# A change to a kernel

A Trainium2 kernel in raw Bass. Each change is traced through the code before it is run; then its result is given, and at the end why.

## The inputs

From the reference program:

~~~python
D_MODEL = 1024
BATCH = 1
SEQ = 256
DEPTH = 1
MIX_WIDTH = D_MODEL
PLE_DIM = 256
DA_WIDTH = MIX_WIDTH // 2
DA_HEADS = 4
DA_V_DIM = DA_WIDTH // DA_HEADS
DA_HEAD_DIM = DA_V_DIM // 2
ROT_DIM = DA_HEAD_DIM // 4
ROPE_THETA = 500000.0
Q_BLOCK = 128
HG_WIDTH = MIX_WIDTH - DA_WIDTH
HG_HEADS = 4
HG_KEY_DIM = HG_WIDTH // HG_HEADS
HG_VAL_DIM = HG_WIDTH // HG_HEADS
CHUNK = 64
D_FF = 2816
CONV_WIDTH = 3
EPS = 1e-6
IN_SPLIT_SIZES = (
    DA_HEADS * 2 * DA_HEAD_DIM,
    DA_HEADS * 2 * DA_HEAD_DIM,
    DA_HEADS * DA_V_DIM,
    HG_HEADS * HG_KEY_DIM,
    HG_HEADS * HG_KEY_DIM,
    HG_HEADS * HG_KEY_DIM,
    HG_HEADS * HG_VAL_DIM,
    HG_HEADS * HG_VAL_DIM,
)
IN_COLS = sum(IN_SPLIT_SIZES)
IN_SPLIT_POINTS = tuple(int(c) for c in np.cumsum(IN_SPLIT_SIZES)[:-1])
HEAD_DIM = 64
FOX_HEADS = 8
DSA_HEADS = 8
IDX_HEADS = 8
IDX_DIM = 32
TOPK_MAX = 256
ROPE_FRACTION = 4
N_SUBLAYERS = 3
NORM_EPS = 1e-6
FOX_WIDTH = FOX_HEADS * HEAD_DIM
def setup_inputs(seed=0):
    out = dict(first_inputs(seed))
    for name, value in second_inputs(seed + 1).items():
        if name != "x":
            out[name + "_2"] = value
    return out
def setup_inputs(seed=0):
    import zlib
    import numpy as np
    out = dict(_drawn_inputs(seed))
    spreads = {}
    factors = {'lam_q1': 8.0,
     'lam_k2': 2.871,
     'hg_lb_gamma': 3.599,
     'hg_norm_g': 2.838,
     'ffn_conv_b': 5.91,
     'norm_ple_g': 7.328,
     'ada_b_2': 3.561,
     'norm_g_2': 4.03,
     'fox_f_bias_2': 64.0,
     'fox_qk_g_2': 8.0,
     'dsa_qk_g_2': 8.0}
    for name, (base, spread) in spreads.items():
        noise = np.random.default_rng([zlib.crc32(name.encode()), seed]).standard_normal(out[name].shape)
        drawn = base * np.exp(spread * noise) if base else spread * noise
        out[name] = jnp.asarray(drawn.astype(out[name].dtype))
    for name, factor in factors.items():
        out[name] = (out[name] * factor).astype(out[name].dtype)
    return out
~~~

## The kernel

This version passes the check below. Parts that the changes do not touch are left out, as marked.

~~~python
from contextlib import ExitStack
import numpy as np
import concourse.bass as bass
from concourse import mybir
ALU = mybir.AluOpType
ACT = mybir.ActivationFunctionType
F32 = mybir.dt.float32
F32R = mybir.dt.float32r
I32 = mybir.dt.int32
BF16 = mybir.dt.bfloat16
AXX = mybir.AxisListType.X
P = 128
S = 256
TT = S // P
D = 1024
KT = D // P
FF = 2816
FSTEP = FF // 256
# ... lines 19 to 28 left out
THETA = 500000.0
IN1, OUT1, FFN1, PLE, PGATE = 0, 16, 20, 53, 54
FFN2, IN2, BRANCH, OUT2, FFN3, CHUNKS = 58, 91, 110, 114, 118, 151
RING = 3
# ... lines 33 to 42 left out
FOX = 8
MISC_AT = [3, 2]
NORM_AT = [j for j, (what, c) in enumerate(IN2_COLS) if what in ("fq", "fk", "dq") or (what, c) == ("misc", 0)]
# ... lines 46 to 65 left out
def constants():
# ... lines 67 to 87 left out
    part("fold")[p, p % 32] = 1.0
    f_a = np.float32(THETA) ** (-np.arange(8, dtype=np.float32) / np.float32(8))
    f_i = np.float32(THETA) ** (-np.arange(0, 8, 2, dtype=np.float32) / np.float32(8))
    for m in range(P):
        if m % 64 < 16:
            part("freq")[m, 0] = f_a[m % 8]
# ... lines 94 to 96 left out
def two_blocks(nc, A, out):
    with ExitStack() as ctx:
        def sb(name, shape, dt=F32):
            return ctx.enter_context(nc.sbuf_tensor(name, [P] + shape, dt))
# ... lines 101 to 103 left out
        def sem(name):
            if name not in sems:
                sems[name] = ctx.enter_context(nc.semaphore(name))
            return sems[name]
        raw = [sb(f"raw{r}", [2048]) for r in range(RING)]
        whi = [sb(f"whi{r}", [2048], F32R) for r in range(RING)]
# ... lines 110 to 117 stand in the diff
        pTl = sb("pTl", [2, S], F32R)
        con = sb("con", [CONST_N])
        trig = sb("trig", [3, 2, S])
        colsA = sb("colsA", [NROW_A])
        colsB = sb("colsB", [NROW_B])
        modT = sb("modT", [72])
        gain2 = sb("gain2", [24])
        small = sb("small", [64])
        gain0 = sb("gain0", [8])
        ones1k = sb("ones1k", [P])
        ones128 = sb("ones128", [P])
        ones = sb("ones", [P])
        rootv = sb("rootv", [S])
        rstd = sb("rstd", [S])
        nb = sb("nb", [KT, S])
        SCR = 14400
        zeros = sb("zeros", [P], BF16)
        negid = sb("negid", [P])
        ksum = sb("ksum", [4, S])[:, :, :]
        scr = sb("scr", [SCR])
# ... lines 138 to 153 left out
        psX = ps("psX", [4, 512])
        psW = psX[:, 0:3, :]
        SC_BANK = [psX[:, 2, :], psA[:, 1, :]]
        PT_BANK = {"fox": [psA[:, 0, :]], "dsa": [psA[:, 0, :], psX[:, 3, :]]}
        psS = psX[:, 3, :]
# ... lines 159 to 161 left out
        def cst(name, n=None):
            at = CONST_AT[name]
            return con[:, at:at + (n or dict(CONST)[name])]
# ... lines 165 to 168 left out
        def colB(name, k=0, n=1):
            return colsB[:, COL_B[name] + k:COL_B[name] + k + n]
# ... lines 171 to 206 left out
        da_w = [at_qk[1][:, 1024 + 512 * i:1536 + 512 * i].rearrange("p (k q) -> p k q", k=2) for i in range(2)]
        da_d = [hq_flat[:, 256 * i:256 * i + 256].rearrange("p (m q) -> p m q", m=2) for i in range(3)]
        rot1 = adacc[:, :]
        hn_sq = at_qk[0].rearrange("p (h s) -> p h s", h=8)[:, 0:4]
        hn_rt = at_qk[0].rearrange("p (h s) -> p h s", h=8)[:, 4:8]
# ... lines 212 to 217 stand in the diff
        gsq = take(KT, P)
        xrow = nb2.rearrange("p k s -> p (k s)").rearrange("p (t d) -> p t d", t=TT)
        grow = gsq.rearrange("p k s -> p (k s)")
        gdiag = f_s
        ada_t, ada_parts = take(512), take(4 * 72)
# ... lines 223 to 238 left out
        ikb = ksum
# ... lines 240 to 246 left out
        def chunk_src(w, c0, cols=256):
            return w.rearrange("(k p) n -> p k n", p=P)[:, :, c0:c0 + cols]
        def kview(buf, k):
            return buf[:, :].rearrange("p (k n) -> p k n", k=k)
        @block.sync
        def _(sp):
            def load(b, srcs, i=0):
                if b >= RING:
                    sp.wait_ge(sem("lo_ready"), b - 2 + 3 * i)
                for n, (dst, src) in enumerate(srcs):
                    sp.dma_start(dst, src).then_inc(sem(f"raw{b % 3}"), 16)
# ... lines 258 to 285 left out
            for table, at, dst in ((ROWS_A, COL_A, rowsA), (ROWS_B, COL_B, rowsB)):
                for name, cnt in table:
                    if name in rows:
                        sp.dma_start(dst[at[name]:at[name] + cnt, :], rows[name]).then_inc(small_load, 16)
# ... lines 290 to 302 left out
            for j in range(3, 16):
                what, c0 = IN1_COLS[j]
                if what in ("hv", "dv"):
                    half, c0 = j % 2, c0 - 256 * (j % 2)
# ... lines 307 to 312 left out
            def ada(u, tile, r=0, cols=256, k0=0, ks=KT):
                if not (isinstance(u, int) and u == 0):
                    sp.wait_ge(sem(f"ada{r}_used"), u)
                c0 = P * tile
                c = slice(c0, c0 + cols) if isinstance(c0, int) else bass.ds(c0, cols)
                sp.dma_start(kview(adar[r], ks), adaw[:, k0:k0 + ks, c]).then_inc(sem(f"ada{r}_loaded"), 16)
# ... lines 319 to 324 left out
            def ffn(b, w1, w3, w2, piece, peel):
# ... lines 326 to 333 left out
                def step(i, more=True):
                    for n, chunk in enumerate((coldyn(b + 2, w1, 256 * i + 256), coldyn(b + 3, w3, 256 * i + 256),
                                               rows2(b + 4, w2, 256 * i))):
                        load(b + 2 + n, chunk, i)
                        if more:
                            piece(i, n)
# ... lines 340 to 394 left out
        def _(act):
# ... lines 396 to 402 left out
                    act.wait_ge(sem("wt_used"), b - 2 + 3 * i)
# ... lines 404 to 410 left out
            def norm(m, need, shift, meanwhile=None, first=0):
# ... lines 412 to 417 left out
                if m == 3:
                    a_.activation(rootv[:, :], psW[:, 2, 0:S], ACT.Ln, bias=eps2).then_inc(sem("ln_done"), 1)
                else:
                    a_.activation(rootv[:, :], psS[:, 0:S], ACT.Ln, bias=eps).then_inc(sem("ln_done"), 1)
                act.wait_ge(sem("ln_done"), m + 1)
                a_.activation(rstd[:, :], rootv[:, :], ACT.Exp, scale=-0.5).then_inc(sem("root_ready"), 1)
                for k in range(KT):
                    act.wait_ge(sem("hs_ready"), KT * m + k + 1)
                    a_.activation(hh[:, k, :], nb[:, k, :], ACT.Identity,
                                  bias=shift(k)).then_inc(sem("hhi_ready"), 1)
                if m == 3:
                    act.wait_ge(sem("mean1_ready"), 1)
                    a_.activation(rootv[:, :], psS[:, 0:S], ACT.Ln, bias=eps).then_inc(sem("final_ln"), 1)
                    act.wait_ge(sem("final_ln"), 1)
                    a_.activation(rootv[:, :], rootv[:, :], ACT.Exp, scale=-0.5).then_inc(sem("final_ready"), 1)
# ... lines 433 to 441 left out
            a_.copy(pTh[:, :, :], psA[:, 3, :].rearrange("p (k s) -> p k s", k=2)).then_inc(sem("p_hi"), 1)
# ... lines 443 to 448 left out
            def place(n):
                act.wait_ge(sem("lev_mm"), n + 1)
                for t in range(TT):
                    src = psA[:, 2 * (n % 2) + t, :].rearrange("p (h s) -> p h s", h=4)
# ... lines 453 to 459 left out
            for j, (what, c0) in enumerate(IN1_COLS[:BESIDE1]):
                if j not in (0, 4):
                    hi(IN1 + j + 2)
                bank = psW[:, j % 3, :]
# ... lines 464 to 467 left out
                if j != 12:
                    act.wait_ge(sem("wt_used"), IN1 + j + 1)
# ... lines 470 to 473 left out
                elif what == "g":
                    a_.copy(gT[:, half:half + 2, :], two).then_inc(sem("in1_read_act"), 1)
                elif what == "hq":
                    a_.copy(hqT[:, half:half + 2, :], two).then_inc(sem("in1_read_act"), 1)
                elif what == "dq":
                    a_.activation(qT[:, half:half + 2, :], two, ACT.Copy, scale=0.125).then_inc(sem("in1_read_act"), 1)
                elif what == "dk":
                    a_.copy(kT[:, half:half + 2, :], two).then_inc(sem("in1_read_act"), 1)
                elif j == 13:
                    for t in range(2):
                        a_.copy(hvt[:, t, :], psW[:, t, :]).then_inc(sem("in1_read_act"), 1)
# ... lines 485 to 492 left out
                if j == 7:
                    a_.preload_act_table_set("silu_and_others")
                    act.wait_ge(sem("in1_read_act"), 8)
                    a_.activation(gT, gT, ACT.Silu).then_inc(sem("g_ready"), 1)
                    a_.activation(condT, colB("c", 0, 8), ACT.Silu).then_inc(sem("cond_ready"), 1)
# ... lines 498 to 520 left out
            def norm_hi(tag, step):
                for half in range(2):
                    act.wait_ge(sem(f"{tag}_of"), half + 1)
                    at = step + 2 * half
                    a_.copy(oh[:, at:at + 2, :], hn_of[:, 2 * half:2 * half + 2, :]).then_inc(sem(f"{tag}_ohi"), 1)
# ... lines 526 to 543 left out
            act.wait_ge(sem("wt_used"), IN1 + 16)
            for t in range(2):
                a_.copy(dvt[:, t, :], psX[:, t, :]).then_inc(sem("in1_read_act"), 1)
# ... lines 547 to 551 left out
            norm_root("hg", lambda half: psX[:, half, :])
# ... lines 553 to 570 left out
            def gate_rows():
                for half in range(2):
                    act.wait_ge(sem("gate_rows"), half + 1)
                    a_.copy(grow[:, 512 * half:512 * half + 512], psX[:, 2 + half, :]).then_inc(sem("gate_rows_set"), 1)
            def ffn(b, f, before_last=None):
                def gate(i):
# ... lines 577 to 592 stand in the diff
                        hi(b + 7, i)
                        return
                    hi(b + 6, i)
                    hi(b + 7, i)
                    act.wait_ge(sem("wt_used"), b + 5 + 3 * i)
                    hidden_hi(i + 1)
# ... lines 599 to 605 stand in the diff
                with act.Fori(0, FSTEP - 2) as i:
                    step(i)
                step(FSTEP - 2)
                if before_last:
                    before_last()
            norm(1, need_pairs(X_OUT1), lambda k: zero, None, 6)
            a_.preload_act_table(ACT.Gelu)
# ... lines 613 to 615 left out
            for j in range(4):
# ... lines 617 to 620 left out
                if j == 3:
                    act.wait_ge(sem("pg_half"), 1)
                    a_.activation(f_s[:, 1, 0:S], psW[:, 0, 0:S], ACT.Sigmoid).then_inc(sem("pg_sig"), 1)
                    squares(3, range(4, 6), need_pairs(X_PGATE))
                act.wait_ge(sem("wt_used"), PGATE + j + 1)
                if j == 3:
                    a_.activation(f_s[:, 1, S:2 * S], psW[:, 1, 0:S], ACT.Sigmoid).then_inc(sem("pg_sig"), 1)
                else:
                    a_.activation(f_s[:, j % 2, :], psW[:, j % 3, :], ACT.Sigmoid).then_inc(sem("pg_sig"), 1)
            norm(3, need_pairs(X_PGATE), lambda k: modT[:, k:k + 1], None, 6)
            a_.preload_act_table(ACT.Silu)
            ffn(FFN2, 1)
            norm(4, lambda k: X_FFN2 + k + 1, lambda k: modT[:, 24 + k:25 + k])
            def head_rms(n):
# ... lines 635 to 639 left out
                a_.activation(m_rt[:, 0:w], psS[:, 0:w], ACT.Ln, bias=eps).then_inc(sem("m_ln"), 1)
                act.wait_ge(sem("m_ln"), n + 1)
                a_.activation(m_rt[:, 0:w], m_rt[:, 0:w], ACT.Exp, scale=-0.5).then_inc(sem("m_root"), 1)
            def evict(j):
                what, c0 = IN2_COLS[j]
                act.wait_ge(sem("wt_used"), IN2 + j + 1)
                bank = psX[:, (j % 3 if j < FOX else (j - FOX) % 2), :]
                two = bank.rearrange("p (a s) -> p a s", a=2)
                if j in NORM_AT:
# ... lines 649 to 651 left out
                    if what == "misc":
                        a_.copy(ikT, bank[:, 256:512]).then_inc(sem("misc_act"), 1)
                    a_.activation(m_sq[:, 0:w], bank[:, 0:w], ACT.Square).then_inc(sem("m_sq"), 1)
                    if what == "dq":
                        half = 2 * (NORM_AT.index(j) - 5)
                        a_.copy(dqT[:, half:half + 2, :], two).then_inc(sem("in2_read_act"), 1)
                elif what == "misc":
                    a_.copy(mcT, bank[:, 0:S]).then_inc(sem("in2_read_act"), 1)
                elif what == "iq":
                    a_.copy(iqT, two).then_inc(sem("in2_read_act"), 1)
                elif what == "fv":
                    a_.copy(fvt[:, :, c0 - 1024:c0 - 768], two).then_inc(sem("in2_read_act"), 1)
                else:
# ... lines 665 to 669 left out
                    a_.copy((gaS if what == "ga" else gbS)[:, k:k + 2, :], two).then_inc(sem("in2_read_act"), 1)
            for j in range(FOX):
# ... lines 672 to 675 left out
                if j == 3:
                    act.wait_ge(sem("mc_tr"), 1)
                    tok = psS[:, 0:S].rearrange("p (t c) -> p t c", t=2)
                    a_.copy(iwt, tok[:, :, 32:40]).then_inc(sem("misc_act"), 1)
                    a_.copy(dvt2, tok[:, :, 64:128]).then_inc(sem("misc_act"), 1)
# ... lines 681 to 694 left out
            def head_copy(tag, h):
# ... lines 696 to 698 left out
                a_.copy(m_w[h % 2], PT_BANK[tag][h % len(PT_BANK[tag])][:, 0:384]).then_inc(sem(f"{tag}_wt"), 1)
            def heads_out(tag, base):
                for c in range(2):
                    act.wait_ge(sem(f"{tag}_pv"), 4 * c + 4)
                    dst = slice(4 * base + 2 * c, 4 * base + 2 * c + 2)
                    a_.copy(oh[:, dst, :], psA[:, 2 + c, :].rearrange("p (a s) -> p a s", a=2)).then_inc(sem(f"{tag}_ohi"), 1)
            def relu_dots(i):
                act.wait_ge(sem("ix_dots"), i + 1)
                a_.activation(relu[i], psS[:, 0:512], ACT.Relu, scale=32 ** -0.5).then_inc(sem("ix_relu"), 1)
# ... lines 708 to 742 left out
            for c in range(2):
                hi(BRANCH + 2 * c + 2)
                hi(BRANCH + 2 * c + 3)
                for t in range(2):
                    act.wait_ge(sem("mg_ready"), 2 * c + t + 1)
                    k = 4 * c + 2 * t
                    a_.copy(hh[:, k:k + 2, :], mg).then_inc(sem("mg_hi"), 1)
# ... lines 750 to 753 left out
            norm(5, lambda k: X_OUT2 + k + 1, lambda k: modT[:, 48 + k:49 + k], None, 4)
            a_.preload_act_table(ACT.Silu)
            act.wait_ge(sem("x_rows"), 1)
            for t in range(TT):
                a_.copy(xrow[:, t, :], psA[:, 2 * t:2 * t + 2, :].rearrange("p a b -> p (a b)")).then_inc(sem("x_rows_set"), 1)
            ffn(FFN3, 2, gate_rows)
        @block.vector
        def _(dve):
            v_ = nc.vector
            chain = [0, 0, 0]
            def link(ins):
                chain[0] += 1
                ins.then_inc(sem("dve_link"), 1)
                dve.wait_ge(sem("dve_link"), chain[0] + chain[1] * chain[2])
            def lo(b, i=0):
                if isinstance(i, int) and b + 3 * i >= CHUNKS:
                    return
                if b == HI_POOL:
                    dve.wait_ge(sem("hi_pool"), 1)
                else:
                    dve.wait_ge(sem("hi_ready"), b + 3 * i + (1 if b < HI_POOL else 0))
                v_.tensor_tensor(wlo[b % 3][:, :], raw[b % 3][:, :], whi[b % 3][:, :].bitcast(F32),
# ... lines 776 to 782 stand in the diff
            def norm(m, gain, shift, between=None):
                dve.wait_ge(sem("root_ready"), m + 1)
                def low(k):
                    dve.wait_ge(sem("hhi_ready"), KT * m + k + 1)
                    v_.scalar_tensor_tensor(hl[:, k, :], nb[:, k, :], shift(k), hh[:, k, :].bitcast(F32),
                                            ALU.add, ALU.subtract).then_inc(sem("hlo_ready"), 1)
# ... lines 789 to 809 left out
            v_.tensor_copy(gain0[:, :], psW[:, 0, 0:8]).then_inc(sem("gain_set"), 1)
# ... lines 811 to 815 left out
            v_.tensor_copy(colsB[:, :], psS[:, P:P + NROW_B]).then_inc(sem("cols_ready"), 1)
# ... lines 817 to 831 left out
            v_.tensor_scalar(omlb, lb, -1.0, 1.0, ALU.mult, ALU.add).then_inc(sem("lb_ready"), 1)
# ... lines 833 to 835 left out
            def angles(part):
                magic = 12582912.0
                c1 = 6.28125
# ... lines 839 to 865 left out
            def diffs(n):
# ... lines 867 to 877 left out
                B = LEVELS[n - 1]
# ... lines 879 to 883 left out
                nb_ = P // B
# ... lines 885 to 895 left out
            def place(n):
                dve.wait_ge(sem("lev_mm"), n + 1)
                dve.wait_ge(sem("lev_placed"), n)
                for t in range(TT):
                    src = psA[:, 2 * (n % 2) + t, :].rearrange("p (h s) -> p h s", h=4)
# ... lines 901 to 926 left out
            for j, (what, c0) in enumerate(IN1_COLS[:BESIDE1]):
# ... lines 928 to 931 left out
                if j == 2:
                    angles(3)
                    for i in range(2):
                        v_.tensor_tensor_reduce(lamp[:, i, :], lamr[:, 2 * i, :], lamr[:, 2 * i + 1, :], 1.0, 0.0,
                                                ALU.mult, ALU.add, lamt[:, i:i + 1]).then_inc(sem("lam_ready"), 1)
# ... lines 937 to 1026 left out
            for j in range(4):
                if j:
                    lo(OUT1 + j + 2)
                if j < 3:
                    dve.wait_ge(sem("wt_used"), OUT1 + j + 1)
                    x = xT[:, 2 * j:2 * j + 2, :]
                    v_.tensor_tensor(x, x, psW[:, j % 3, :].rearrange("p (a s) -> p a s", a=2), ALU.add).then_inc(sem("x_ready"), 1)
            dve.wait_ge(sem("out1_half"), 1)
            v_.tensor_tensor(xT[:, 6, :], xT[:, 6, :], psW[:, 0, 0:S], ALU.add).then_inc(sem("x_ready"), 1)
            dve.wait_ge(sem("wt_used"), OUT1 + 4)
            v_.tensor_tensor(xT[:, 7, :], xT[:, 7, :], psW[:, 1, 0:S], ALU.add).then_inc(sem("x_ready"), 1)
            gatep = psW[:, 0, :].rearrange("p (a s) -> p a s", a=2)
            upp = psW[:, 1, :].rearrange("p (a s) -> p a s", a=2)
            def conv(f, nb_, i, first):
                dve.wait_ge(sem("wt_used"), nb_ + 1 + 3 * i)
                if first:
                    dve.wait_ge(sem("ge_ready"), FSTEP * f + i + first)
                for t in range(2):
                    def tap(j):
                        if isinstance(i, int):
                            return colsA[:, 22 * j + 2 * (i + first) + t:22 * j + 2 * (i + first) + t + 1]
                        return colsA[:, bass.ds(2 * i + (22 * j + 2 * first + t), 1)]
                    ft = f_t[:, t, :]
                    link(v_.tensor_scalar(ft, gatep[:, t, :], tap(1), tap(3), ALU.mult, ALU.add))
# ... lines 1051 to 1056 stand in the diff
                    dve.wait_ge(sem("ada0_used"), u + 1)
                elif isinstance(u, int) and u == 0:
                    dve.wait_ge(sem("cond_ready"), 1)
                w, acc = kview(adar[r], ks), adacc[:, 0:2048 // ks]
                for k in range(ks):
                    c = condT[:, 4 * r + k:4 * r + k + 1]
                    if r == 0 and k == 0:
                        ins = v_.tensor_scalar(acc, w[:, k, :], c, None, ALU.mult)
                    else:
                        ins = v_.scalar_tensor_tensor(acc, w[:, k, :], c, acc, ALU.mult, ALU.add)
# ... lines 1067 to 1069 left out
                if r or ks == KT:
                    n = 2048 // ks
                    dve.wait_ge(sem(f"ada{r}_used"), (group if r else u) + 1)
                    link(v_.transpose(ada_t[:, 0:n], acc))
                    c0 = 88 + 16 * group if r else 8 * u + (88 if isinstance(u, int) and u >= 2 * FSTEP else 0)
                    dst = ada_parts[:, c0:c0 + n // 32] if isinstance(c0, int) else ada_parts[:, bass.ds(c0, n // 32)]
                    v_.tensor_reduce(dst, ada_t[:, 0:n].rearrange("p (b k) -> p b k", k=32), AXX, ALU.add).then_inc(sem("ada_part"), 1)
            def hidden(f, nb_, i, first):
                dve.wait_ge(sem("wt_used"), nb_ + 1 + 3 * i)
# ... lines 1079 to 1085 stand in the diff
                v_.tensor_tensor(ol[:, q:q + 2, :], f_a, oh[:, q:q + 2, :].bitcast(F32), ALU.subtract).then_inc(sem("flo_ready"), 1)
            def piece(f, i, part):
                if f == 0 and part:
                    ada_piece(i + 1)
                if f == 1:
                    ada_piece(i + 1 + FSTEP, part, 4, i + 1)
                if f == 2 and part and isinstance(i, int) and i + 1 < ADA_TAIL:
# ... lines 1093 to 1100 stand in the diff
                if last:
                    hidden_lo(f, i, 1, 2)
                    piece(f, i, 1)
                lo(b + 6, i)
                if not last:
                    piece(f, i, 1)
                    lo(b + 7, i)
                    hidden_lo(f, i, 1)
            def half_gate(f):
                modulation(f + 1, MOD_AT[f], MOD_AT[f + 1])
                g = modT[:, 48 * f - 32:48 * f - 24]
                link(v_.tensor_scalar(g, g, 0.5, None, ALU.mult))
            def rows_out():
                dve.wait_ge(sem("gate_rows_set"), 2)
                dve.wait_ge(sem("x_rows_set"), 2)
                for g in range(4):
                    half = slice(512 * (g % 2), 512 * (g % 2) + 512)
                    dve.wait_ge(sem("rows_done"), g + 1)
                    link(v_.tensor_tensor(part_sum[:, g, :], psA[:, g, :], grow[:, half], ALU.mult))
                    y = xrow[:, g // 2, half]
# ... lines 1121 to 1128 stand in the diff
                piece(f, -1, 1)
                lo(b + 4)
                hidden_lo(f, 0, 0)
# ... lines 1132 to 1150 stand in the diff
                    gains(2)
                if f == 2:
                    rows_out()
                    return
                for k in range(KT):
                    if k < KT - 1:
                        dve.wait_ge(sem("acc_done"), (KT - 1) * f + k + 1)
                    else:
                        dve.wait_ge(sem("wt_used"), b + 33)
                    if gate is None:
                        ins = v_.tensor_tensor(xT[:, k, :], xT[:, k, :], acc(k), ALU.add)
                    else:
                        ins = v_.scalar_tensor_tensor(xT[:, k, :], acc(k), gate(k), xT[:, k, :], ALU.mult, ALU.add)
# ... lines 1164 to 1173 left out
            link(v_.tensor_scalar(gain_s, gain_s, eps, 1.0 / D, ALU.add, ALU.mult))
            for k in range(KT):
                v_.tensor_scalar(gsq[:, k, :], ones[:, :], gain_s[:, k:k + 1], None, ALU.mult).then_inc(sem("gsq_ready"), 1)
            for j in range(4):
                lo(PGATE + j + 2)
                dve.wait_ge(sem("pg_sig"), j + 1)
                dve.wait_ge(sem("wt_used"), PLE + 1)
                if j == 3:
                    for t in range(2):
# ... lines 1183 to 1185 left out
                        v_.tensor_tensor(xT[:, 6 + t, :], xT[:, 6 + t, :], sg, ALU.add).then_inc(sem("x_ready"), 1)
# ... lines 1187 to 1190 left out
                v_.tensor_tensor(xT[:, v, :], xT[:, v, :], sg, ALU.add).then_inc(sem("x_ready"), 1)
            norm(3, lambda k: gain_f[:, k:k + 1], lambda k: modT[:, k:k + 1])
            dve.wait_ge(sem("final_ready"), 1)
# ... lines 1194 to 1198 left out
            def normed(n):
# ... lines 1200 to 1203 left out
                if what == "dq":
                    dst = dqT[:, 2 * n - 10:2 * n - 8, :].rearrange("p a s -> p (a s)")
                    src = dst
                else:
                    dst = dkT if what == "misc" else {"fq": fqT, "fk": fkT}[what][:, 2 * (n // 3):2 * (n // 3) + 2, :].rearrange("p a s -> p (a s)")
                    src = psW[:, NORM_AT[n] % 3, 0:w]
                v_.scalar_tensor_tensor(dst, src, gain, m_rt[:, 0:w], ALU.mult, ALU.mult).then_inc(sem("in2_read_dve"), 1)
            for j in range(FOX):
# ... lines 1212 to 1221 left out
                if j == 3:
                    dve.wait_ge(sem("in2_read_act"), 1)
                    v_.tensor_scalar(lgs[0][0:8, :], mcT[0:8, :], ffb, None, ALU.add).then_inc(sem("ff_x"), 1)
# ... lines 1225 to 1246 left out
            def head_max(tag, h, bias0, bias1):
# ... lines 1248 to 1250 left out
                bank = SC_BANK[h % 2]
# ... lines 1252 to 1265 left out
            def out_lo(tag, base):
                for c in range(2):
                    dve.wait_ge(sem(f"{tag}_ohi"), c + 1)
                    dst = slice(4 * base + 2 * c, 4 * base + 2 * c + 2)
                    v_.tensor_tensor(ol[:, dst, :], psA[:, 2 + c, :].rearrange("p (a s) -> p a s", a=2),
                                     oh[:, dst, :].bitcast(F32), ALU.subtract).then_inc(sem(f"{tag}_olo"), 1)
# ... lines 1272 to 1288 left out
            def admitted(qt):
                d = (sc0, sc1[:, P:2 * P])[qt]
                v_.tensor_tensor(d, d, cst("admit")[:, P:2 * P], ALU.add).then_inc(sem("ix_sum"), 1)
# ... lines 1292 to 1360 left out
            for c in range(2):
                lo(BRANCH + 2 * c + 2)
                lo(BRANCH + 2 * c + 3)
                dve.wait_ge(sem("wt_used"), BRANCH + 2 * c + 2)
                for t in range(2):
# ... lines 1366 to 1375 left out
                    v_.tensor_tensor(mg, ga, gb, ALU.add).then_inc(sem("mg_ready"), 1)
# ... lines 1377 to 1380 left out
            for j in range(4):
                lo(OUT2 + j + 2)
                if j < 3:
                    dve.wait_ge(sem("wt_used"), OUT2 + j + 1)
                else:
                    dve.wait_ge(sem("out2_half"), 1)
                for t in range(2):
                    k = 2 * j + t
                    if k == 7:
                        dve.wait_ge(sem("wt_used"), OUT2 + 4)
                    y = psX[:, t, 0:S] if j == 3 else psA[:, j, 256 * t:256 * t + 256]
                    v_.scalar_tensor_tensor(xT[:, k, :], y, modT[:, 40 + k:41 + k],
                                            xT[:, k, :], ALU.mult, ALU.add).then_inc(sem("x_ready"), 1)
# ... lines 1394 to 1396 left out
        def _(pe):
            def have(b, i=0):
                pe.wait_ge(sem("lo_ready"), b + 1 + 3 * i)
            def mm3(dst, ws, w, xh, xl, start, stop):
                wh, wl = (w(kview(b, ws[1])) for b in (whi[ws[0] % 3], wlo[ws[0] % 3]))
# ... lines 1402 to 1404 left out
            def mm3t(dst, ws, w, xh, xl, start, stop):
                wh, wl = (w(kview(b, ws[1])) for b in (whi[ws[0] % 3], wlo[ws[0] % 3]))
# ... lines 1407 to 1409 left out
            def gemm(b, bank, xh, xl, i=0, merged=False):
                have(b, i)
                order = [(t, k) for t in range(2) for k in range(KT)]
                if merged:
                    order = [(t, k) for k in range(KT) for t in range(2)]
                for t, k in order:
                    if merged and t == 0 and k % 2 == 0:
                        pe.wait_ge(sem("mg_lo"), k // 2 + 1)
                    start = k == 0 and (t == 0 or not merged)
                    ins = mm3(bank[:, 256 * t:256 * t + 256], (b, KT), lambda w: w[:, k, P * t:P * t + P],
                              xh[:, k, :], xl[:, k, :], start, k == KT - 1)
                ins.then_inc(sem("wt_used"), 1)
            def gemm_pair(b, banks, m, warm=0, between=None):
                for _w in range(warm):
                    pe.matmul(psW[:, 2, :], zeros[:, :], zeros[:, 0:1].broadcast_to([P, 512]), start=True, stop=True, skip_group_check=True)
                for n in range(2):
                    have(b + n)
                    wh, wl = (kview(x, KT) for x in (whi[(b + n) % 3], wlo[(b + n) % 3]))
                    for k in range(KT):
                        if n == 0:
                            pe.wait_ge(sem("hhi_ready"), KT * m + k + 1)
                        for t in range(2):
                            dst = banks[n][:, 256 * t:256 * t + 256]
                            pe.matmul(dst, wh[:, k, P * t:P * t + P], hh[:, k, :], start=(k == 0 and t == 0), stop=False, skip_group_check=True)
                            pe.matmul(dst, wl[:, k, P * t:P * t + P], hh[:, k, :], start=False, stop=False, skip_group_check=True)
                if between:
                    between()
                for n in range(2):
                    wh = kview(whi[(b + n) % 3], KT)
                    for k in range(KT):
                        if n == 0:
                            pe.wait_ge(sem("hlo_ready"), KT * m + k + 1)
                        for t in range(2):
# ... lines 1443 to 1448 stand in the diff
                    if t:
                        between()
                    free(t)
                    for k in range(KT):
                        ins = mm3(halves[:, t, :], (b, KT), lambda w: w[:, k, P * t:P * t + P], xh[:, k, :], xl[:, k, :], k == 0, k == KT - 1)
                    ins.then_inc(sem("wt_used" if t else first_half), 1)
            def gemm_half(b, dst, t):
                if t == 0:
                    have(b)
                for k in range(KT):
                    ins = mm3(dst, (b, KT), lambda w: w[:, k, P * t:P * t + P], hh[:, k, :], hl[:, k, :], k == 0, k == KT - 1)
                return ins
            def gemm_tok512(b, bank, half, t):
                if t == 0:
                    have(b)
                for k in range(4):
                    kk = 4 * half + k
                    ins = mm3t(bank, (b, 4), lambda w: w[:, k, :], hh[:, kk, P * t:P * t + P], hl[:, kk, P * t:P * t + P],
                               kk == 0, kk == KT - 1)
                return ins
            def gemm_tok(b, bank):
                have(b)
                for t in range(2):
                    for k in range(KT):
                        ins = mm3t(bank[:, 256 * t:256 * t + 256], (b, KT), lambda w: w[:, k, :],
                                   hh[:, k, P * t:P * t + P], hl[:, k, P * t:P * t + P], k == 0, k == KT - 1)
                ins.then_inc(sem("wt_used"), 1)
            def mean(m, k):
                pe.wait_ge(sem("sq_ready"), KT * m + k + 1)
                ins = pe.matmul(psS[:, 0:S], ones1k[:, :], nb[:, k, :], start=(k == 0), stop=(k == KT - 1),
                                skip_group_check=True)
# ... lines 1480 to 1492 left out
            pe.transpose(psW[:, 0, 0:8], rowsG[0:8, :], ident[0:8, 0:8]).then_inc(sem("gain_tr"), 1)
            pe.wait_ge(sem("small_set"), 1)
            means(0)
            def rows_and_p():
                pe.wait_ge(sem("small_loaded"), 16 * 16)
                pe.transpose(psS[:, 0:NROW_A], rowsA[0:NROW_A, :], ident[0:NROW_A, 0:NROW_A])
                pe.transpose(psS[:, P:P + NROW_B], rowsB[0:NROW_B, :], ident[0:NROW_B, 0:NROW_B]).then_inc(sem("cols_tr"), 1)
# ... lines 1500 to 1520 left out
            def rot(m):
# ... lines 1522 to 1525 left out
                pe.matmul(psX[:, ROT_BANK[m], :], rotA, x, start=True, stop=True).then_inc(sem("rot1"), 1)
            def scores(n, m):
# ... lines 1528 to 1533 left out
                pe.matmul(psX[:, 2 + n % 2, 256 * m:256 * m + 256], qT[r, h, P * qt:P * qt + P], kT[r, h, :],
                          start=(m == 0), stop=True, skip_group_check=True).then_inc(sem("da_sc" if m else "da_sc0"), 1)
# ... lines 1536 to 1539 left out
            for j in range(2, BESIDE1):
# ... lines 1541 to 1544 left out
                if j >= 12:
                    for t in range(2):
                        ins = gemm_tok512(IN1 + j, psW[:, t, :], j % 2, t)
                    ins.then_inc(sem("wt_used"), 1)
# ... lines 1549 to 1591 left out
            gemm_tok512(IN1 + 14, psX[:, 1, :], 0, 1).then_inc(sem("wt_used"), 1)
# ... lines 1593 to 1598 left out
            gemm_tok512(IN1 + 15, psX[:, 1, :], 1, 1).then_inc(sem("wt_used"), 1)
# ... lines 1600 to 1635 left out
            for j in range(3):
                for t in range(2):
                    ins = out_piece(j, t, range(4), False, True)
                ins.then_inc(sem("wt_used"), 1)
            gemm_halves(OUT1 + 3, psW[:, 0:2, 0:S], oh, ol, "out1_half", lambda t: pe.wait_ge(sem("x_ready"), X_OUT1 + 1 + t),
# ... lines 1641 to 1645 left out
            def down(b, i, f, first):
                have(b, i)
                pe.wait_ge(sem("flo_ready"), FSTEP * f + i + first)
                if f == 2:
# ... lines 1650 to 1652 left out
                    ins.then_inc(sem("wt_used"), 1)
                    return
                for o in range(KT):
                    for k in range(2):
                        ins = mm3(acc(o), (b, 2), lambda w: w[:, k, P * o:P * o + P], oh[:, k, :], ol[:, k, :], False, False)
                ins.then_inc(sem("wt_used"), 1)
            def ada_fold(f):
# ... lines 1660 to 1694 stand in the diff
                pe.wait_ge(sem("flo_ready"), FSTEP * (f + 1))
                if f == 2:
                    for g in range(4):
                        for k in range(2):
                            ins = row_products(b + 32, g, k, 2, k == 1)
                        ins.then_inc(sem("rows_done"), 1)
                    return
                for o in range(KT):
# ... lines 1703 to 1707 left out
                    ins.then_inc(sem("acc_done" if o < KT - 1 else "wt_used"), 1)
                    if o == 2 - f:
                        ada_fold(f)
# ... lines 1711 to 1718 left out
            have(PLE)
# ... lines 1720 to 1723 left out
            ins.then_inc(sem("wt_used"), 1)
# ... lines 1725 to 1735 left out
            gemm_halves(PGATE + 3, psW[:, 0:2, 0:S], hh, hl, "pg_half", lambda t: pe.wait_ge(sem("pg_sig"), 1 + t), first_gain_means)
# ... lines 1737 to 1741 left out
            def head_mean(n):
# ... lines 1743 to 1748 left out
                pe.matmul(psS[:, 0:w], mean64, m_sq[:, 0:w], start=True, stop=True).then_inc(sem("m_mean"), 1)
# ... lines 1750 to 1756 left out
            for j in range(2, FOX):
                what, c0 = IN2_COLS[j]
# ... lines 1759 to 1762 left out
                elif (what, c0) == ("misc", 1):
                    gemm_half(IN2 + j, psW[:, j % 3, 0:S], 0).then_inc(sem("wt_used"), 1)
# ... lines 1765 to 1774 left out
            def rotate_pairs(n):
# ... lines 1776 to 1789 left out
                pe.matmul(psS[:, 0:512 if two else S], rot, x, start=True, stop=True).then_inc(sem("rot2"), 1)
# ... lines 1791 to 1794 left out
            def head_pt(tag, h):
# ... lines 1796 to 1800 left out
                bank = PT_BANK[tag][h % n]
                pe.matmul(bank[:, 0:128], p[:, 0:128], d[:, 0, :], start=True, stop=True, skip_group_check=True)
                pe.matmul(bank[:, 128:256], p[:, 128:256], d[:, 1, :], start=False, stop=True, skip_group_check=True)
                pe.matmul(bank[:, 256:384], p[:, 256:384], d[:, 1, :], start=False, stop=True, skip_group_check=True).then_inc(sem(f"{tag}_pt"), 1)
            def head_pv(tag, v_of, h):
# ... lines 1806 to 1809 left out
                dst = psA[rows, 2 + t // 2, 256 * (t % 2):256 * (t % 2) + 256]
                pe.matmul(dst, v_of(h, 0), w[:, 0:256], start=(t % 2 == 0), stop=False, skip_group_check=True)
                pe.matmul(dst[:, P:2 * P], v_of(h, 1), w[:, 256:384], start=False, stop=True,
                          skip_group_check=True).then_inc(sem(f"{tag}_pv"), 1)
            def fox_score(h, bank):
                r = slice(64 * (h % 2), 64 * (h % 2) + 64)
                for qt in range(2):
                    w = P * (qt + 1)
                    dst = bank[:, P * qt:P * qt + w]
# ... lines 1819 to 1824 left out
            def beside(g, t):
# ... lines 1826 to 1829 left out
                if t:
                    ins.then_inc(sem("wt_used"), 1)
# ... lines 1832 to 1908 left out
                ins.then_inc(sem("wt_used"), 1)
# ... lines 1910 to 1940 left out
~~~

## The check

Each version is built for the chip and then run in the instruction-level simulator with its race detector on. The run must end, and the outputs must be finite and agree with the reference within bounds. A version can fail by a data race, a semaphore race, a deadlock, NaN or inf, wrong values, a read of memory that it has not written, or a refusal by the build. The simulator fills memory that was never written with NaN and refuses most reads of bytes that still belong to an earlier tile. The race detector takes semaphore waits and drains, with what follows from them, as order. Queue order serves between TensorE's matmuls and transposes, except in the row-tile case below; on another engine it does not order a compute instruction's write after an earlier compute instruction's read, whatever the distance. It also counts as data races, when nothing orders them, two engines on one PSUM bank and 32-partition quadrant, reads included; two matmuls from different row tiles of one tiling mode into one bank and quadrant; and two Pool instructions in which different Q7 cores both read or both write the same 16 partitions, the cores being counted from each operand's start partition. A wait on an engine's compute instruction covers its earlier compute instructions. Most reads of SBUF or PSUM bytes last written under another tensor's name are refused, padding included.

## Change 1, to the kernel above

~~~diff
--- before.py
+++ after.py
@@ -110,8 +110,8 @@
         wlo = [sb(f"wlo{r}", [2048], F32R) for r in range(RING)]
         adacc = sb("adacc", [512])
         xT = sb("xT", [KT, S])
-        hh = sb("hh", [KT, S], F32R)
-        hl = sb("hl", [KT, S], F32R)
+        hhl = sb("hhl", [KT, 2, S], F32R)
+        hh, hl = hhl[:, :, 0, :], hhl[:, :, 1, :]
         oh = sb("oh", [KT, S], F32R)
         ol = sb("ol", [KT, S], F32R)
         pTh = sb("pTh", [2, S], F32R)
@@ -212,6 +212,7 @@
         hn_of = at_qk[1].rearrange("p (h s) -> p h s", h=8)[:, 0:4]
         take = region()
         f_t, f_g, f_a = take(2, S), take(2, S), take(2, S)
+        f_u = ksum[:, 0:2, :]
         f_s = take(2, 512)
         adar = [take(2048) for _ in range(2)]
         nb2 = take(KT, S)
@@ -577,16 +578,25 @@
                     if f == 0:
                         act.wait_ge(sem("conv_ready"), i + 1)
                     else:
+                        act.wait_ge(sem("gsum_ready"), FSTEP * (f - 1) + i + 1)
+                    a_.activation(f_g, f_t, ACT.Gelu if f == 0 else ACT.Silu).then_inc(sem("ge_ready"), 1)
+                def low_gate(i):
+                    if f:
                         act.wait_ge(sem("wt_used"), b + 3 * i + (1 if isinstance(i, int) and i == 0 else 0))
-                    a_.activation(f_g, f_t if f == 0 else psW[:, 0, :].rearrange("p (a s) -> p a s", a=2),
-                                  ACT.Gelu if f == 0 else ACT.Silu).then_inc(sem("ge_ready"), 1)
+                        a_.copy(f_t, psX[:, 0:2, S:2 * S]).then_inc(sem("low_gate"), 1)
+                def low_up(i):
+                    if f:
+                        act.wait_ge(sem("wt_used"), b + 3 * i + (2 if isinstance(i, int) and i == 0 else 1))
+                        a_.copy(f_u, psX[:, 2:4, S:2 * S]).then_inc(sem("low_up"), 1)
                 def hidden_hi(i, q=0):
                     act.wait_ge(sem("actf_ready"), FSTEP * f + i + 1)
                     a_.copy(oh[:, q:q + 2, :], f_a).then_inc(sem("fhi_ready"), 1)
                 def step(i):
+                    act.wait_ge(sem("actf_ready"), FSTEP * f + i + 1)
+                    low_gate(i + 1)
                     hi(b + 5, i)
-                    act.wait_ge(sem("actf_ready"), FSTEP * f + i + 1)
                     gate(i + 1)
+                    low_up(i + 1)
                     if isinstance(i, int):
                         hidden_hi(i + 1, 2)
                         hi(b + 6, i)
@@ -599,7 +609,9 @@
                 hi(b + 2)
                 if f:
                     act.wait_ge(sem("actf_ready"), FSTEP * f)
+                low_gate(0)
                 gate(0)
+                low_up(0)
                 hi(b + 3)
                 hi(b + 4)
                 hidden_hi(0)
@@ -776,7 +788,8 @@
                                  ALU.subtract).then_inc(sem("lo_ready"), 1)
             def modulation(pieces, c0, c1):
                 dve.wait_ge(sem("ada_fold"), pieces)
-                link(v_.tensor_tensor(modT[:, c0:c1], psS[:, 256 + c0:256 + c1], colB("ada_b", c0, c1 - c0), ALU.add))
+                src = psS if c1 < 72 else psX[:, 0, :]
+                link(v_.tensor_tensor(modT[:, c0:c1], src[:, 256 + c0:256 + c1], colB("ada_b", c0, c1 - c0), ALU.add))
             def gains(s):
                 link(v_.scalar_tensor_tensor(gain2[:, 8 * s:8 * s + 8], modT[:, 24 * s + 8:24 * s + 16], 1.0,
                                              colB("norm_g", 8 * s, 8), ALU.add, ALU.mult))
@@ -1051,6 +1064,9 @@
                     link(v_.scalar_tensor_tensor(ft[:, 1:S], gatep[:, t, 0:S - 1], tap(0), ft[:, 1:S], ALU.mult, ALU.add))
                     ins = v_.scalar_tensor_tensor(ft[:, 0:S - 1], gatep[:, t, 1:S], tap(2), ft[:, 0:S - 1], ALU.mult, ALU.add)
                 ins.then_inc(sem("conv_ready"), 1)
+            def gate_sum(f, nb_, i, first):
+                dve.wait_ge(sem("low_gate"), FSTEP * (f - 1) + 1 + i + first)
+                v_.tensor_tensor(f_t, psX[:, 0:2, 0:S], f_t, ALU.add).then_inc(sem("gsum_ready"), 1)
             def ada_piece(u, r=0, ks=KT, group=None):
                 dve.wait_ge(sem(f"ada{r}_loaded"), 16 * (group if r else u) + 16)
                 if r:
@@ -1079,7 +1095,10 @@
                 dve.wait_ge(sem("ge_ready"), FSTEP * f + 1 + i + first)
                 if f > 0 or first:
                     dve.wait_ge(sem("flo_ready"), FSTEP * f + i + first)
-                v_.tensor_tensor(f_a, f_g, upp, ALU.mult).then_inc(sem("actf_ready"), 1)
+                if f:
+                    dve.wait_ge(sem("low_up"), FSTEP * (f - 1) + 1 + i + first)
+                    link(v_.tensor_tensor(f_a, psX[:, 2:4, 0:S], f_u, ALU.add))
+                v_.tensor_tensor(f_a, f_g, f_a if f else upp, ALU.mult).then_inc(sem("actf_ready"), 1)
             def hidden_lo(f, i, first, q=0):
                 dve.wait_ge(sem("fhi_ready"), FSTEP * f + 1 + i + first)
                 dve.wait_ge(sem("actf_ready"), FSTEP * f + 1 + i + first)
@@ -1093,8 +1112,7 @@
                     ada_piece(i + 1 + 2 * FSTEP)
             def step(f, b, i):
                 last = isinstance(i, int) and i == FSTEP - 2
-                if f == 0:
-                    conv(f, b + 2, i, 1)
+                (gate_sum if f else conv)(f, b + 2, i, 1)
                 lo(b + 5, i)
                 piece(f, i, 0)
                 hidden(f, b + 3, i, 1)
@@ -1121,8 +1139,7 @@
                     v_.tensor_tensor(y, y, part_sum[:, g, :], ALU.add).then_inc(sem("out_ready"), 1)
             def ffn(b, f, gate):
                 lo(b + 2)
-                if f == 0:
-                    conv(f, b, 0, 0)
+                (gate_sum if f else conv)(f, b, 0, 0)
                 piece(f, -1, 0)
                 lo(b + 3)
                 hidden(f, b + 1, 0, 0)
@@ -1132,19 +1149,21 @@
                 peel = ADA_TAIL - 1 if f == 2 else 0
                 for i in range(peel):
                     step(f, b, i)
-                links, start = [12, 7, 0][f], chain[0]
+                links = [12, 8, 1][f]
+                chain[0] -= links * peel
+                start = chain[0]
                 chain[1] = links
                 with dve.Fori(peel, FSTEP - 2) as i:
                     chain[2] = i
                     step(f, b, i)
                 assert chain[0] - start == links, (chain[0] - start, links)
                 chain[0], chain[1], chain[2] = start + links * (FSTEP - 2), 0, 0
+                step(f, b, FSTEP - 2)
                 if f == 2:
                     half_gate(f)
                     for k in range(KT):
                         v_.tensor_scalar(gdiag[:, k // 4, P * (k % 4):P * (k % 4) + P], ident, modT[:, 64 + k:65 + k], None,
                                          ALU.mult).then_inc(sem("gate_diag"), 1)
-                step(f, b, FSTEP - 2)
                 if f == 1:
                     half_gate(f)
                     gains(1)
@@ -1443,6 +1462,39 @@
                             ins = pe.matmul(banks[n][:, 256 * t:256 * t + 256], wh[:, k, P * t:P * t + P], hl[:, k, :],
                                             start=False, stop=(k == KT - 1), skip_group_check=True)
                     ins.then_inc(sem("wt_used"), 1)
+            def wide_pair(b, m, second):
+                for n in range(2):
+                    if n:
+                        second()
+                    have(b + n)
+                    wh, wl = (kview(x, KT) for x in (whi[(b + n) % 3], wlo[(b + n) % 3]))
+                    for k in range(KT):
+                        if n == 0:
+                            pe.wait_ge(sem("hhi_ready"), KT * m + k + 1)
+                        for t in range(2):
+                            dst = psX[:, 2 * n + t, 0:S]
+                            pe.matmul(dst, wh[:, k, P * t:P * t + P], hh[:, k, :], start=(k == 0), stop=False, skip_group_check=True)
+                            pe.matmul(dst, wl[:, k, P * t:P * t + P], hh[:, k, :], start=False, stop=(k == KT - 1), skip_group_check=True)
+                for n in range(2):
+                    wh = kview(whi[(b + n) % 3], KT)
+                    for k in range(KT):
+                        if n == 0:
+                            pe.wait_ge(sem("hlo_ready"), KT * m + k + 1)
+                        for t in range(2):
+                            ins = pe.matmul(psX[:, 2 * n + t, S:2 * S], wh[:, k, P * t:P * t + P], hl[:, k, :],
+                                            start=False, stop=(k == KT - 1), skip_group_check=True)
+                    ins.then_inc(sem("wt_used"), 1)
+            def wide(b, n, i):
+                have(b, i)
+                wh, wl = (kview(x[b % 3], KT) for x in (whi, wlo))
+                for t in range(2):
+                    bank = psX[:, 2 * n + t, :]
+                    for k in range(KT):
+                        pe.matmul(bank, wh[:, k, P * t:P * t + P], hhl[:, k, :, :].rearrange("p a s -> p (a s)"),
+                                  start=(k == 0), stop=(k == KT - 1), skip_group_check=True)
+                        ins = pe.matmul(bank[:, 0:S], wl[:, k, P * t:P * t + P], hh[:, k, :], start=False, stop=(k == KT - 1),
+                                        skip_group_check=True)
+                ins.then_inc(sem("wt_used"), 1)
             def gemm_halves(b, halves, xh, xl, first_half, free, between):
                 have(b)
                 for t in range(2):
@@ -1660,35 +1712,44 @@
                 pe.wait_ge(sem("ada_part"), (FSTEP, 2 * FSTEP, 2 * FSTEP + ADA_TAIL)[f])
                 c0, c1 = MOD_AT[f], MOD_AT[f + 1]
                 for q in range(4):
-                    ins = pe.matmul(psS[32 * q:32 * q + 32, 256 + c0:256 + c1], cst("fold"), ada_parts[:, 4 * c0 + q:4 * c1:4],
+                    ins = pe.matmul((psX[:, 0, :] if f == 2 else psS)[32 * q:32 * q + 32, 256 + c0:256 + c1], cst("fold"), ada_parts[:, 4 * c0 + q:4 * c1:4],
                                     start=True, stop=True, skip_group_check=True)
                 ins.then_inc(sem("ada_fold"), 1)
             def ffn(b, f, m, acc_free):
                 if f == 2:
-                    gemm_pair(b, [psW[:, 0, :], psW[:, 1, :]], m, 0)
+                    wide_pair(b, m, lambda: None)
                 pe.wait_ge(sem(acc_free[0]), acc_free[1])
                 for a in range(4):
                     pe.matmul(psA[:, a, :], zeros[:, :], zeros[:, 0:1].broadcast_to([P, 512]), start=True, stop=False, skip_group_check=True)
-                if f < 2:
+                if f == 0:
                     gemm_pair(b, [psW[:, 0, :], psW[:, 1, :]], m, 0)
                 if f == 1:
-                    pe.wait_ge(sem("final_ready"), 1)
+                    wide_pair(b, m, lambda: pe.wait_ge(sem("final_ready"), 1))
                 def step(i):
-                    pe.wait_ge(sem("ge_ready" if f else "conv_ready"), FSTEP * f + i + 1)
-                    gemm(b + 2, psW[:, 0, :], hh, hl, i)
+                    if f:
+                        pe.wait_ge(sem("gsum_ready"), FSTEP * (f - 1) + i + 1)
+                        wide(b + 2, 0, i)
+                    else:
+                        pe.wait_ge(sem("conv_ready"), i + 1)
+                        gemm(b + 2, psW[:, 0, :], hh, hl, i)
                     pe.wait_ge(sem("actf_ready"), FSTEP * f + i + 1)
-                    gemm(b + 3, psW[:, 1, :], hh, hl, i)
+                    if f:
+                        wide(b + 3, 1, i)
+                    else:
+                        gemm(b + 3, psW[:, 1, :], hh, hl, i)
+                    if f == 2 and isinstance(i, int) and i == FSTEP - 2:
+                        pe.wait_ge(sem("gsum_ready"), 2 * FSTEP)
+                        ada_fold(f)
                     down(b + 4, i, f, 1)
                 peel = ADA_TAIL if f == 2 else 0
                 for i in range(peel):
                     step(i)
-                if f == 2:
-                    ada_fold(f)
                 with pe.Fori(peel, FSTEP - 2) as i:
                     step(i)
                 step(FSTEP - 2)
                 if f == 2:
                     pe.wait_ge(sem("gate_diag"), KT)
+                    pe.wait_ge(sem("actf_ready"), 3 * FSTEP)
                     for half in range(2):
                         pe.matmul(psX[:, 2 + half, :], ones[:, :], gdiag[:, half, :], start=True, stop=True).then_inc(sem("gate_rows"), 1)
                 have(b + 32)
~~~

### Trace

1. Hunks in order.
 - `hhl` [8,2,256] F32R replaces `hh` and `hl`, which become interleaved views.
 - `f_u` is `ksum[:, 0:2, :]`.
 - ACT `ffn`: `gate` waits `gsum_ready` for f>0 and reads `f_t`; `low_gate` copies psX banks 0-1, columns 256-511, to `f_t`; `low_up` copies banks 2-3 to `f_u`; the `actf_ready` wait moves ahead of `hi(b + 5, i)`.
 - `modulation` reads bank 0 when c1 is 72.
 - DVE: `gate_sum`, a linked add in `hidden`, links [12, 8, 1], a peel correction, and the f=2 gate after the last step.
 - PE: `wide_pair` and `wide`, `ada_fold(2)` into bank 0 inside the last step, `final_ready` moved, and an `actf_ready` wait before the gate rows.

2. Views. `hhl` takes 8·2·256·4 = 16 KiB per partition, the sum of the two old tensors. `hh[:, k, :]` stays a contiguous 256-element row, and `hh[:, k:k+2, :]` is a legal strided view. `hhl[:, k, :, :]` flattens to 512 contiguous elements, hh then hl. Every printed use slices along k. Uses in left-out lines cannot be checked.

3. Arithmetic of `wide`. At k=0 `start` covers a whole bank: the columns get Wh·hh | Wh·hl, then `bank[:, 0:S]` adds Wl·hh with start=False. High half plus low half equals the three products of `mm3`. One output is 512 fp32 = 2 KiB, one bank.
 `wide_pair` starts with 256 columns. Is its low half accumulating onto stale values? The Trainium skill's PSUM page says the first flagged matmul clears the bits of the whole bank on the quadrants written, so the first low write at columns 256-511 overwrites and the later seven add. Each (n, t) has its own bank 2n+t, so no start cuts another group.

4. Counters, f=1 with b=58. `wide_pair` raises `wt_used` to 59 and 60. `low_gate(0)` waits b+0+1 = 59; `low_up(0)` waits b+0+2 = 60. Gate chunk for index 1 is b+2, giving count b+3; `low_gate(1)` waits b+3. Up chunk b+3 gives b+4; `low_up(1)` waits b+4. Index 5: b+15 and b+16. Index 10: gate chunk b+29 gives b+30, and the wait is b+30.
 `gate_sum` waits low_gate 11(f-1)+1+i+first: 1 at the start, 11 at the end of f=1, 12 to 22 for f=2. `gsum_ready` follows the same count and `gate(i)` waits 11(f-1)+i+1. All agree.

5. Buffer reuse. Can `low_gate(i+1)` overwrite `f_t` while the ACT activation of index i reads it? ACT queue order would not serve. The chain is `ge_ready` → DVE `hidden(i)` → `actf_ready` 11f+i+1, and ACT's step now opens with that wait, before `low_gate`. The same wait covers `f_g` and DVE's reads of `f_u` before `low_up(i+1)`. On first entry `actf_ready` ≥ 11f stands before `low_gate(0)`. In f=2 the scratch bytes had other users; `wt_used` FFN3+1 follows `hhi_ready` and `hlo_ready` of norm 5, hence the earlier ACT and DVE work.
 `f_a` is written by the new add only after the `flo_ready` wait, and the multiply reads it after `link`.

6. PSUM banks. PE's `wide(b + 2, 0, i)` rewrites banks 0-1 after `gsum_ready` i+1, which follows `low_gate(i)` and the DVE read. `wide(b + 3, 1, i)` rewrites banks 2-3 after `actf_ready`, which follows `low_up` and the add. ACT and DVE are kept in order on these banks: the DVE reads in `gate_sum` and `hidden` wait for the matching ACT copy, and the next ACT copy waits for the `wt_used` of PE's rewrite. Every vector operation has one PSUM input, within the skill's limit.
 Entry to f=1: bank 2 was read by the Ln of norm 3, upstream of `hhi_ready`; bank 3's last Ln precedes `final_ready`, awaited in `second()` before n=1 writes banks 2-3. Does that earlier wait close a cycle? ACT needs the `hhi` copies and `mean1_ready`, neither of which can follow this pair: the previous pair had no callback and `final_ready` directly followed it. The exact lines issuing `mean1` are omitted.

7. Deadlock through the moved wait. ACT step i waits for DVE `hidden(i)`, which sits in DVE step i-1 after `lo(b + 5, i-1)`; its `hi` was issued in ACT step i-1. Up chunk b+3i was made by `hi(b + 6, i-2)`. `low_gate(i+1)` needs gate chunk b+3i+2, from `hi(b + 5, i-1)`, and the PE down before it needs `hi(b + 7, i-2)` and `flo_ready` i, all earlier. `low_up(i+1)` needs chunk b+3i+3 from `hi(b + 6, i-1)`. In the prologue, `low_up(0)` precedes `hi(b + 3)` but needs only chunk b+1. No cycle.

8. Links. Old f=1 had 7 and f=2 had 0 in the loop; the one new `link` in `hidden` gives 8 and 1, and f=0 has none of it. For f=2, peel p: the base becomes c-p, and at i=p the target is c-p+1+p = c+1, correct. After the loop it is c-p+9, exactly c plus 9-p turns. Peeled steps run with `chain[1]` zero and count normally. The final step then continues from that value.

9. The f=2 tail. In step 9 PE waits `gsum_ready` 22, so the last gate sum has left banks 0-1, then folds into bank 0 at 256+c0 with c1=72. DVE finishes step 9 and its `half_gate` waits `ada_fold`; its last step needs ACT and the already issued `wide`, so the fold arrives. `modulation` picks bank 0 exactly when c1 is 72. For f=1 the fold still uses bank 3, after `flo_ready` 22, when `hidden` has finished with it. Gate rows write banks 2-3 after `actf_ready` 33 = 3·11, the last `hidden`. `ada_part` pieces are all issued in peeled steps, unchanged.

10. `f_u` bytes: `low_up` writes them under `ksum` before each DVE read. The riskiest access is the f=1 write to banks 2-3 in `wide_pair`, closed by `pe.wait_ge(sem("final_ready"), 1)`, with the WAR on `f_t` closed by the moved `actf_ready` wait. No printed line breaks; what remains is omitted uses of `hh` and `ksum`. The forecast is that the check will be met.

Verdict before the run: it passes the check (chance of passing: 84 in 100).

### Result

The version passed the check. It also gave the right result on a Trainium2 chip.

## Why change 1 passed

A near version deadlocked:

~~~text
DeadlockException: Deadlock detected!
simulate(): machine quiescent with 7 timeline(s) still parked — deadlock:
  Core 0: DVE waits for an instruction of its own.
  The program has branches, so an instruction said to be still to come may never run.
  Core 0: DVE is stuck at I-3170 (TensorTensor, kernel.py:1101): dve_link (Sem216) is 411 and must be >= 413. DVE I-3166 (TensorTensor, kernel.py:1100) adds 1 on each pass of its loop, and DVE is stuck in that loop at I-3170; 7 more instructions would add to it.
[cut]
~~~

From that version to this one:

~~~diff
--- before.py
+++ after.py
@@ -1150,5 +1150,7 @@
                 for i in range(peel):
                     step(f, b, i)
-                links, start = [12, 8, 1][f], chain[0]
+                links = [12, 8, 1][f]
+                chain[0] -= links * peel
+                start = chain[0]
                 chain[1] = links
                 with dve.Fori(peel, FSTEP - 2) as i:
~~~

The link count is where the near version broke. Rule, from the code: `link` waits for `chain[0] + chain[1] * chain[2]`, and inside the loop `chain[2]` is the loop index, which starts at `peel`, not 0. Before change 1 the f=2 entry of `links` was 0, so the index added nothing and the start did not matter. The new `link(v_.tensor_tensor(f_a, psX[:, 2:4, 0:S], f_u, ALU.add))` makes the entry 1.

With c links made before the loop, the first trip then waits for c+1+peel, while only c+1 increments exist. The near version shows this. DVE sits at the multiply after that add, `dve_link` being 411 where 413 is needed. The difference of 2 fits `peel = ADA_TAIL - 1` with a tail of 3, which `take(4 * 72)` also gives: 288 columns hold three groups of 8 from 264.

`chain[0] -= links * peel` lowers the base by the same amount, so the first target is c+1. After the loop, `start + links * (FSTEP - 2)` is c - 2 + 9 = c + 7, for the seven trips from 2 to 8. At f=1, `peel` is 0 and the line changes nothing.

The run passed the simulator check and also gave the right result on a Trainium2 chip.

The trace in hindsight. The forecast was right. Step 8 decided it: it worked the target as "c-p+1+p = c+1" and the end as "c-p+9", both correct with p = 2, and the near version's 411 against 413 confirms the p it cancels.

Step 9 is false where it says the `ada_part` pieces "are all issued in peeled steps": `piece(f, -1, 1)` issues the first in the prologue, and the two peeled steps issue the other two.

Step 6's argument that the producers of `mean1_ready` cannot follow the pair is an inference from the old order, not a reading of the code, since those lines are left out. The passing run settles that doubt, and the omitted uses of `hh` and `ksum` in steps 2 and 10, for this version.

To carry over. When a change adds the first counted wait to a loop that starts above zero, recompute the target for the first trip: where the base is the count already made before the loop, as `chain[0]` is here, base plus count times index must subtract the count times the starting index, and the value after the loop must match the trips run.
